# A change to a kernel

A Trainium2 kernel in Tile for eight cores. Each change is traced through the code before it is run; then its result is given, and at the end why.

## The inputs

From the reference program:

~~~python
D_MODEL = 1024
BATCH = 1
SEQ = 512
DEPTH = 2
CHUNK = 64
SC_WIDTH = D_MODEL // 2
SC_KERNEL = 3
GLA_HEADS = 4
GLA_DK = D_MODEL // 2 // GLA_HEADS
GLA_DV = D_MODEL // GLA_HEADS
GLA_RANK = 16
GLA_GATE_NORM = 16.0
CF_KERNEL = 31
MLP_HIDDEN = 4 * D_MODEL
EPS = 1e-6
GLA_KEY = GLA_HEADS * GLA_DK
GLA_VAL = GLA_HEADS * GLA_DV
AB_SPLIT = (SC_WIDTH, SC_WIDTH, SC_WIDTH, GLA_KEY, GLA_KEY, GLA_VAL, GLA_VAL, GLA_RANK)
AB_IN = sum(AB_SPLIT)
AB_MIX = SC_WIDTH + GLA_VAL
kernel_name = "hybrid_shortconv_gla_conformer_trunk"
_drawn_inputs = setup_float32
def setup_float32(seed: int = 0) -> dict:
    key = jax.random.key(0)
    ks = iter(jax.random.split(key, 32))
    ne = (DEPTH + 1) // 2
    no = DEPTH // 2
    D = D_MODEL
    def nrm(shape, scale):
        return jax.random.normal(next(ks), shape, jnp.float32) * scale
    def gain(shape):
        return 1.0 + nrm(shape, 0.02)
    return {
        "x": nrm((BATCH, SEQ, D), 1.0),
        "norm_mix_pre": gain((DEPTH, D)),
        "norm_mix_post": gain((DEPTH, D)),
        "norm_mlp_pre": gain((DEPTH, D)),
        "norm_mlp_post": gain((DEPTH, D)),
        "ab_w_in": nrm((ne, D, AB_IN), D ** -0.5),
        "gla_w_gk2": nrm((ne, GLA_RANK, GLA_KEY), GLA_RANK ** -0.5),
        "gla_b_gk2": nrm((ne, GLA_KEY), 0.01),
        "sc_w_conv": nrm((ne, SC_KERNEL, SC_WIDTH), SC_KERNEL ** -0.5),
        "gla_norm_g": gain((ne, GLA_DV)),
        "ab_w_out": nrm((ne, AB_MIX, D), AB_MIX ** -0.5),
        "cf_w_pw1": nrm((no, D, 2 * D), D ** -0.5),
        "cf_b_pw1": nrm((no, 2 * D), 0.01),
        "cf_w_dw": nrm((no, CF_KERNEL, D), CF_KERNEL ** -0.5),
        "cf_b_dw": nrm((no, D), 0.01),
        "cf_ln_g": gain((no, D)),
        "cf_ln_b": nrm((no, D), 0.01),
        "cf_w_pw2": nrm((no, D, D), D ** -0.5),
        "cf_b_pw2": nrm((no, D), 0.01),
        "mlp_w1": nrm((DEPTH, D, MLP_HIDDEN), D ** -0.5),
        "mlp_w2": nrm((DEPTH, MLP_HIDDEN, D), MLP_HIDDEN ** -0.5),
    }
def setup_float32(seed=0):
    import zlib
    import numpy as np
    out = dict(_drawn_inputs(seed))
    spreads = {}
    factors = {'norm_mix_post': 2.914,
     'norm_mlp_pre': 3.347,
     'norm_mlp_post': 10.866,
     'gla_b_gk2': 8.0,
     'gla_norm_g': 5.177,
     'cf_b_pw1': 8.0,
     'cf_b_dw': 5.486,
     'cf_ln_g': 24.762,
     'cf_ln_b': 49.831,
     'cf_b_pw2': 35.471}
    for name, (base, spread) in spreads.items():
        noise = np.random.default_rng([zlib.crc32(name.encode()), seed]).standard_normal(out[name].shape)
        drawn = base * np.exp(spread * noise) if base else spread * noise
        out[name] = __import__('jax').numpy.asarray(drawn.astype(out[name].dtype))
    for name, factor in factors.items():
        out[name] = (out[name] * factor).astype(out[name].dtype)
    return out
def setup_inputs():
    return {k: jnp.asarray(v).astype(jnp.bfloat16) for k, v in setup_float32(0).items()}
~~~

## The kernel

This version passes the check below. Parts that the changes do not touch are left out, as marked.

~~~python
import numpy as np
import concourse.tile as tile
import concourse.bass as bass
from concourse import mybir
from concourse.libnrt import PhysicalAddress, get_dma_mask_from_physical, logical_to_physical_core_id
BF = mybir.dt.bfloat16
F32 = mybir.dt.float32
A = mybir.ActivationFunctionType
Op = mybir.AluOpType
ALL = [list(range(8))]
EPS = 1e-6
def input_shard_spec():
    m = ("core_a", "core_b", "hbm")
    return {
        "mlp_w1": (None, None, m),
        "cf_w_dw": (None, None, m),
        "cf_b_dw": (None, m),
    }
def kernel(tc, ins, outs):
    nc = tc.nc
    class Pinned:
        def __init__(self, eng):
            self.eng = eng
        def __getattr__(self, nm):
            f = getattr(self.eng, nm)
            def call(*a, **k):
                return tc.keep_in_program_order(f(*a, **k))
            return call
    V, S, P, T = Pinned(nc.vector), Pinned(nc.scalar), Pinned(nc.gpsimd), Pinned(nc.tensor)
# ... lines 30 to 52 left out
    with contextlib.ExitStack() as st:
        sb = st.enter_context(tc.sbuf_pool(name="sb", bufs=1))
        pm = st.enter_context(tc.psum_pool(name="pm", bufs=4))
        px = st.enter_context(tc.psum_pool(name="px", bufs=2))
        py = st.enter_context(tc.psum_pool(name="py", bufs=1))
        alias = {"hf1": "hf0", "hf2": "hf0", "xrow": "sg", "oall": "w_p2", "ud0": "rdst2", "ud1": "rdst3", "ud2": "rsrc2", "ud3": "rsrc3", "xc": "of", "sig": "sg", "EqR": "rdst2", "RB2": "rdst3", "ksb": "rsrc2", "kd": "rsrc3", "E2": "Ek", "gsb": "odst0", "gcl": "D", "dgr":"odst1", "xt": "rsrc0", "onesf": "rdst0", "r2b": "junk", "us": "of"}
        def tl(name, shape, dt=BF):
            return sb.tile(shape, dt, name=alias.get(name, name))
        def mm_bank(name="mm"):
            return pm.tile([128, 512], F32, name="mm")
        L = nc.sync
        G = nc.gpsimd
        identf = tl("identf", [128, 128], F32)
        S.dma_start(out=identf[:], in_=ident_d[:])
        vrA = tl("vrA", [8, 128])
        S.dma_start(out=vrA[:], in_=ins["norm_mix_pre"][0:1, :].rearrange("l (c p) -> (l c) p", p=128))
# ... lines 69 to 75 left out
        def gate(t, src):
            if src is not None:
                P.tensor_copy(t, src)
        def wcols(name, off, n, mul, src=None):
            t = tl(name, [128, 8, n])
            gate(t[0:1, 0, 0:1], src)
            L.dma_start(out=t[:], in_=w_in[:, bass.ds(j * mul + off, n)].rearrange("(k p) c -> p k c", p=128))
            return t
# ... lines 84 to 104 left out
        G.dma_start(out=foldf[:], in_=fold_d[:])
        fold = tl("fold", [128, 32])
        for nm, r0 in (("norm_mix_pre", 0), ("norm_mix_post", 16), ("norm_mlp_pre", 32), ("norm_mlp_post", 48)):
            G.dma_start(out=vr[r0:r0 + 16, :], in_=ins[nm][:, :].rearrange("l (c p) -> (l c) p", p=128))
# ... lines 109 to 120 left out
        w_p2 = tl("w_p2", [128, 8, 1024])
        def load_w1(l, src=None):
            for k in range(0, 8, 4):
                gate(w1[l][0:1, k, 0:1], src)
                L.dma_start(out=w1[l][:, k:k + 4], in_=ins["mlp_w1"][l, k * 128:(k + 4) * 128].rearrange("(k p) c -> p k c", p=128))
        def load_w2(src, k):
            gate(w2[0][0:1, k, 0:1], src)
            L.dma_start(out=w2[0][:, k:k + 2], in_=ins["mlp_w2"][0, bass.ds(pid * 512 + k * 128, 256), :].rearrange("(k p) c -> p k c", p=128))
# ... lines 129 to 135 left out
        w2r = [0, 0, 0, 0]
        def load_w2f(cnt, src):
            w2v = ins["mlp_w2"][1].rearrange("(r h p) c -> h p r c", h=4, p=128)
            for _ in range(cnt):
                hb, nm, n, i0, i1 = w2q.pop(0)
                if i0 == 0:
                    w2t[nm] = tl(nm, [128, n, 1024])
                t = w2t[nm]
                gate(t[0:1, i0, 0:1], src)
                r = w2r[hb]
                L.dma_start(out=t[:, i0:i1], in_=w2v[hb, :, r:r + i1 - i0])
                for i in range(i0, i1):
                    w2f[hb, r + i - i0] = t[:, i]
                w2r[hb] += i1 - i0
        def load_p1(src, h):
            gate(w_p1[0:1, h, 0, 0:1], src)
            L.dma_start(out=w_p1[:, h], in_=ins["cf_w_pw1"][0, :, bass.ds(pid * 128 + h * 1024, 128)].rearrange("(k p) c -> p k c", p=128))
        def load_p2(src, k0, k1):
            for k in range(k0, k1, 2):
                gate(w_p2[0:1, k, 0:1], src)
                L.dma_start(out=w_p2[:, k:k + 2], in_=ins["cf_w_pw2"][0, k * 128:(k + 2) * 128].rearrange("(k p) c -> p k c", p=128))
# ... lines 157 to 179 left out
        ssq = tl("ssq", [128, 3], F32)
        def warm(n, rhs=None):
            d = mm_bank()
            for _ in range(n):
                T.matmul(d[:], lhsT=onesd[:], rhs=wz[:] if rhs is None else rhs, start=True, stop=True)
        V.tensor_copy(ident[:], identf[:])
        warm(3)
        vpa = px.tile([128, 16], BF, name="sm")
# ... lines 188 to 191 left out
        KK = tl("KK", [128, 4, 4, 64])
        V.memset(KK[:], 0.0)
        at = tl("at", [128, 2, 128])
        V.memset(at[:], 0.0)
        up = tl("up", [128, 30 + 512])
        V.memset(up[:, 0:30], 0.0)
        vec = tl("vec", [128, 128], F32)
        vecb = tl("vecb", [128, 32])
        def bc(col, n=8, w=64):
            return vec[:, col:col + n].unsqueeze(2).broadcast_to([128, n, w])
        def bca(w):
            return veca[:, 0:8].unsqueeze(2).broadcast_to([128, 8, w])
# ... lines 204 to 206 left out
        RB = tl("RB", [128, 258], F32)
# ... lines 208 to 211 left out
        hr = hT[:, :, 2:258]
        def proj(o, w, c0=0, n=128, rhs=None, ks=range(8)):
            for k in ks:
                T.matmul(o, lhsT=w[:, k, c0:c0 + n], rhs=(hr if rhs is None else rhs)[:, k], start=(k == 0), stop=(k == 7), skip_group_check=True)
            return o
        lr_ps = mm_bank()[:, 0:32].rearrange("p (q c) -> p q c", q=2)
        rb_ps = mm_bank()[:, 0:256]
        lrt = tl("lrt", [128, 2, 16])
        tps = []
        for q in range(2):
            S.activation(junk[:], xt[:, q], A.Square, accum_out=ssq[:, q:q + 1])
            tp = px.tile([128, 8, 128], BF, name="sm")
# ... lines 224 to 226 left out
            warm(2)
        S.activation(rs[:, 0:2], ssq[:, 0:2], A.Ln, scale=1.0 / 1024, bias=eps[:])
        S.activation(rs[:, 0:2], rs[:, 0:2], A.Exp, scale=-0.5)
        def evac(q, a, b):
            V.tensor_tensor(out=hT[:, a:b, 2 + q * 128:2 + (q + 1) * 128], in0=tps[q][:, a:b], in1=veca[:, a:b].unsqueeze(2).broadcast_to([128, b - a, 128]), op=Op.mult)
# ... lines 232 to 236 left out
        lrp = px.tile([16, 256], BF, name="sm")
        for q in range(2):
            for k in range(8):
                T.matmul(lr_ps[:, q], lhsT=hr[:, k, q * 128:(q + 1) * 128], rhs=w_lr[:, k], start=(k == 0), stop=(k == 7), skip_group_check=True)
            V.tensor_scalar(out=lrt[:, q], in0=lr_ps[:, q], scalar1=rs[:, q:q + 1], scalar2=None, op0=Op.mult)
            if q == 0:
                warm(1)
# ... lines 244 to 246 left out
        V.tensor_tensor(out=dgr[:], in0=identf[:].unsqueeze(1).broadcast_to([128, 2, 128]), in1=rs[:, 0:2].unsqueeze(2).broadcast_to([128, 2, 128]), op=Op.mult)
        vpb = px.tile([128, 2], BF, name="sm")
        T.transpose(vpb[:, 0:1], vrB[:], ident[0:1, 0:1])
        V.tensor_copy(veca[:, 8:9], vpb[:, 0:1])
        gk_ps = mm_bank()[:, 0:256]
        T.matmul(gk_ps, lhsT=wgk2[:], rhs=lrT[:], start=True, stop=True)
        T.matmul(rb_ps, lhsT=onesf[:, 0:128], rhs=dgr[:].rearrange("p q c -> p (q c)"), start=True, stop=True)
        t1 = tl("t1", [128, 256], F32)
        xg = tl("xg", [128, 256], F32)
        S.activation(t1[:], gk_ps, A.Abs, bias=veca[:, 8:9])
        V.tensor_scalar(out=xg[:], in0=gk_ps, scalar1=veca[:, 8:9], scalar2=-160.0, op0=Op.add, op1=Op.max)
        S.activation(t1[:], t1[:], A.Exp, scale=-1.0)
        S.activation(t1[:], t1[:], A.Ln, bias=1.0)
        S.copy(RB[:, 2:258], rb_ps)
        S.activation(junk[0:2], xh[:], A.Square, accum_out=ssq[0:2, 2:3])
        P.tensor_tensor(out=RB2[:], in0=RB[:], in1=RB[:], op=Op.mult)
        k_ps = proj(mm_bank()[:, 0:256], w_k)
        v_ps = mm_bank()[:].rearrange("p (b c) -> p b c", b=2)
        for tb in range(2):
            for k in range(8):
                T.matmul(v_ps[:, tb], lhsT=hr[:, k, tb * 128:(tb + 1) * 128], rhs=w_v[:, k], start=(k == 0), stop=(k == 7), skip_group_check=True)
        vsb = tl("vsb", [128, 2, 256])
        V.scalar_tensor_tensor(out=xg[:], in0=xg[:], scalar=0.0, in1=t1[:], op0=Op.min, op1=Op.subtract)
        ksb = tl("ksb", [128, 256])
        V.tensor_tensor_scan(out=Gt[:, 1:257], data0=onesf[:], data1=xg[:], initial=0.0, op0=Op.mult, op1=Op.add)
        ge16 = tl("ge16", [128, 1], F32)
        V.tensor_scalar(out=ge16[:], in0=Gt[:, 256:257], scalar1=1.0 / 16, scalar2=None, op0=Op.mult)
        V.tensor_tensor(out=ksb[:], in0=k_ps, in1=RB[:, 2:258], op=Op.mult)
        E2 = tl("E2", [128, 256], F32)
        S.activation(E2[:], Gt[:, 1:257], A.Exp, scale=-1.0 / 16, bias=ge16[:])
        kdE = tl("kdE", [128, 256])
        V.tensor_tensor(out=kdE[:], in0=ksb[:], in1=E2[:], op=Op.mult)
        S.activation(rs[0:2, 2:3], ssq[0:2, 2:3], A.Ln, scale=1.0 / 1024, bias=eps[0:2])
        S.activation(rs[0:2, 2:3], rs[0:2, 2:3], A.Exp, scale=-0.5)
        for tb in range(2):
            S.activation(vsb[:, tb], v_ps[:, tb], A.Copy, scale=rs[:, tb:tb + 1])
        q_ps = mm_bank()[:, 0:256]
        kdp = px.tile([128, 2, 128], BF, name="sm")
        for tb in range(2):
# ... lines 286 to 292 left out
        D = tl("D", [128, 256], F32)
        sm = tl("sm_", [128, 132], F32)
        V.tensor_tensor(out=D[:].rearrange("p (m i) -> p m i", i=16), in0=Gm, in1=ref.unsqueeze(2).broadcast_to([128, 16, 16]), op=Op.subtract)
        kdET = tl("kdET", [128, 2, 128])
        V.tensor_copy(kdET[:], kdp[:])
        s_ps = py.tile([128, 256], F32, name="acc1")
# ... lines 299 to 305 left out
        def c44(x):
            return x.unsqueeze(2).broadcast_to([128, 4, 4])
        def s4(o):
            return sm[:, o:o + 16].rearrange("p (c s) -> p c s", c=4)
        V.tensor_tensor(out=s4(0), in0=refc, in1=c44(gs), op=Op.subtract)
        V.tensor_tensor(out=s4(16), in0=c44(ge), in1=refc, op=Op.subtract)
        Sout = tl("Sout", [128, 256])
        V.tensor_copy(Sout[:], s_ps[:])
        V.tensor_copy(sm[:, 48:64], ref)
        V.tensor_tensor(out=sm[:, 128:132], in0=ge, in1=gs, op=Op.subtract)
        V.tensor_tensor(out=sm[:, 64:128].rearrange("p (c s r) -> p c s r", c=4, s=4), in0=refc.unsqueeze(3).broadcast_to([128, 4, 4, 4]), in1=refc.unsqueeze(2).broadcast_to([128, 4, 4, 4]), op=Op.subtract)
        V.tensor_scalar(out=sm[:, 64:128], in0=sm[:, 64:128], scalar1=0.0, scalar2=None, op0=Op.min)
        V.memset(sm[:, 32:48], 0.0)
        S.activation(sm[:], sm[:], A.Exp, scale=1.0 / 16)
        S.activation(Eq[:], D[:], A.Exp, scale=1.0 / 16)
        er, el, erX, ec = sm[:, 0:16], sm[:, 16:32], sm[:, 48:64], sm[:, 128:132]
        dfac = sm[:, 64:128].rearrange("p (c s r) -> p c s r", c=4, s=4)
        def sub(x):
            return x[:].rearrange("p (m i) -> p m i", i=16)
        def b16(x):
            return x.unsqueeze(2).broadcast_to([128, 16, 16])
        kk = tl("kk", [128, 256])
        V.tensor_tensor(out=kk[:], in0=ksb[:], in1=Ek[:], op=Op.mult)
        kd = tl("kd", [128, 256])
        V.tensor_tensor(out=sub(kd), in0=sub(kk), in1=b16(el), op=Op.mult)
        kk4 = kk[:].rearrange("p (c s i) -> p c s i", c=4, s=4)
        g_ps = [mm_bank()[:, 0:256], mm_bank()[:, 0:256]]
        gsb = tl("gsb", [128, 2, 256], F32)
        gcl = tl("gcl", [128, 256], F32)
        sgt = tl("sgt", [128, 2, 256], F32)
        def gate_half(b):
            V.tensor_tensor(out=gsb[:, b], in0=g_ps[b], in1=RB[:, 2:258], op=Op.mult)
            V.tensor_scalar(out=gcl[:], in0=gsb[:, b], scalar1=-40.0, scalar2=None, op0=Op.max)
            S.activation(sgt[:, b], gcl[:], A.Exp, scale=-1.0)
            S.activation(sgt[:, b], sgt[:, b], A.Ln, bias=1.0)
            S.activation(sgt[:, b], sgt[:, b], A.Exp, scale=-1.0)
        proj(g_ps[0], w_g, 0)
        vps = px.tile([128, 128], BF, name="sm")
        T.transpose(vps[:], vr[:], ident[:])
        S.copy(vec[:], vps[:])
        S.copy(vecb[:], vps[:, 96:128])
        gate_half(0)
        qq = tl("qq", [128, 256])
        EqR = tl("EqR", [128, 256], F32)
        V.tensor_tensor(out=EqR[:], in0=Eq[:], in1=RB[:, 2:258], op=Op.mult)
        V.scalar_tensor_tensor(out=qq[:], in0=q_ps, scalar=float(128 ** -0.5), in1=EqR[:], op0=Op.mult, op1=Op.mult)
        kdp = px.tile([128, 2, 128], BF, name="sm")
# ... lines 353 to 356 left out
        tph = px.tile([128, 8, 2], BF, name="sm")
# ... lines 358 to 360 left out
        V.scalar_tensor_tensor(out=hT[:, :, 0:2], in0=tph[:], scalar=flags[:, 0:1], in1=bca(2), op0=Op.mult, op1=Op.mult)
        qb = tl("qb", [128, 256])
        V.tensor_tensor(out=sub(qb), in0=sub(qq), in1=b16(er), op=Op.mult)
        dg3 = tl("dg3", [128, 3, 128])
        Srx = tl("Srx", [128, 8, 256])
        with tc.collective(replica_groups=ALL, shared_outs=[Srx[:]], sems=1) as cc:
            inc = cc.remote_dma_broadcast_einops(Srx[:], Sout[:], remote_sem=cc.sems[0], repeat="R p f -> S p R f")
            qx = tl("qx", [128, 256])
            for s in range(4):
                if s == 1:
                    w_sb = wcols("w_sb", 512, 128, 128, Sout[0:1, 0:1])
                    for c0, c1 in ((0, 1), (1, 3)):
                        gate(w_o[0:1, c0, 0:1], Sout[0:1, 0:1])
                        src = ins["ab_w_out"][0, bass.ds(j * 128, 128), :].rearrange("(k p) c -> p k c", p=128) if c0 == 0 else ins["ab_w_out"][0, bass.ds(j * 256 + 512, 256), :].rearrange("(k p) c -> p k c", p=128)
                        L.dma_start(out=w_o[:, c0:c1], in_=src)
                P.tensor_tensor(out=KK[:, s, :, 0:16 * (s + 1)].rearrange("p c (s i) -> p c s i", i=16), in0=kk4[:, :, 0:s + 1],
# ... lines 377 to 396 left out
        HV = (slice(0, 4), slice(4, 8))
        def bk(r, n=4):
            return r[:].unsqueeze(1).broadcast_to([128, n, 64])
        def prep(gcol):
            S.activation(sqx[:], xres[:], A.Square)
            S.mul(xb2[:], xres[:], 2.0)
            if gcol is not None:
                V.tensor_tensor(out=xg2[:], in0=xres[:], in1=bc(gcol), op=Op.mult)
        def prep_pe():
            ps = px.tile([128, 64], F32, name="sm")
            for k in range(8):
                T.matmul(ps[:], lhsT=onesd[:], rhs=sqx[:, k], start=(k == 0), stop=(k == 7))
            S.copy(sx2[:], ps[:])
        e4 = tl("e4", [128, 2, 64], F32)
        def norms(ys2, gpost, gpre, homog, early):
            ps1 = px.tile([128, 64], F32, name="sm")
            if homog:
                T.matmul(ps1[:], lhsT=identf[:], rhs=e4[:, 0], start=True, stop=False)
            for a, b, y in ys2:
                if b == 8:
# ... lines 417 to 420 left out
                V.tensor_tensor(out=ygg[:, a:b], in0=yg[:, a:b], in1=bc(gpre + a, b - a), op=Op.mult)
                if early:
                    (P if a < 6 else V).tensor_tensor(out=st2[:, a:b, 0], in0=xb2[:, a:b], in1=yg[:, a:b], op=Op.mult)
                    if a < 6:
                        S.activation(st2[:, a:b, 1], yg[:, a:b], A.Square)
                for k in range(a, b):
                    T.matmul(ps1[:], lhsT=onesd[:], rhs=sq[:, k], start=(k == 0 and not homog), stop=(k == 7))
            if homog:
                S.activation(lg[:], ps1[:], A.Ln)
            else:
                S.activation(lg[:], ps1[:], A.Ln, bias=eps[:])
            S.activation(r1[:], lg[:], A.Exp, scale=-0.5)
            S.activation(r1q[:], lg[:], A.Exp, scale=-1.0)
            if early:
                S.activation(st2[:, 6:8, 1], yg[:, 6:8], A.Square)
        def stat_mm(ps2, a, b):
            for k in range(a, b):
                T.matmul(ps2[:], lhsT=onesd[:], rhs=st2[:, k], start=(k == 0), stop=(k == 7))
        def stat_sum(ps2):
            V.tensor_tensor(out=m1[:], in0=ps2[:, 0], in1=r1[:], op=Op.mult)
            V.tensor_tensor(out=m2[:], in0=ps2[:, 1], in1=r1q[:], op=Op.mult)
            V.tensor_tensor(out=m1[:], in0=m1[:], in1=sx2[:], op=Op.add)
            V.tensor_tensor(out=m1[:], in0=m1[:], in1=m2[:], op=Op.add)
        Sb = tl("Sb", [128, 3, 256])
        u02 = mm_bank()[:].rearrange("p (b c) -> p b c", b=2)
        u1 = mm_bank()[:, 0:256]
        T.matmul(u02[:, 0], lhsT=kdT[0:64, 0], rhs=vsb[0:64, 0], start=True, stop=True, skip_group_check=True)
        T.matmul(u1, lhsT=kdT[64:128, 0], rhs=vsb[64:128, 0], start=True, stop=True, skip_group_check=True)
        T.matmul(u02[:, 1], lhsT=kdT[0:64, 1], rhs=vsb[0:64, 1], start=True, stop=True, skip_group_check=True)
        at_ps = px.tile([128, 2, 64], F32, name="sm")
        for c in range(4):
            pb = (c % 2) * 64
            for s in range(4):
                T.matmul(at_ps[pb:pb + 64, c // 2, s * 16:(s + 1) * 16], lhsT=KK[:, s, c], rhs=qq[:, c * 64 + s * 16:c * 64 + (s + 1) * 16], start=True, stop=True)
        sx = proj(mm_bank()[:, 0:258], w_sx, rhs=hT)
        sxs = tl("sxs", [128, 258], F32)
        S.copy(Sb[:, 0], u02[:, 0])
        gate_half(1)
        for h in range(2):
            hp = slice(h * 64, h * 64 + 64)
            V.tensor_tensor(out=at[hp, :, hp], in0=at_ps[hp], in1=tri[hp].unsqueeze(1).broadcast_to([64, 2, 64]), op=Op.mult)
        Sin = tl("Sin", [128, 256])
        V.tensor_scalar(out=Sin[:], in0=Srx[:, bass.ds(vj, 1), :].rearrange("p a f -> p (a f)"), scalar1=flags[:, 0:1], scalar2=None, op0=Op.mult)
        V.scalar_tensor_tensor(out=Sb[:, 1], in0=Sb[:, 0], scalar=ec[:, 1:2], in1=u1, op0=Op.mult, op1=Op.add)
        V.scalar_tensor_tensor(out=Sb[:, 2], in0=Sb[:, 1], scalar=ec[:, 2:3], in1=u02[:, 1], op0=Op.mult, op1=Op.add)
        sc_ps = mm_bank()[:, 0:258]
        proj(sc_ps, w_sc, rhs=hT, ks=range(6))
        o_ps = [py.tile([128, 256], F32, name=f"acc{b}") for b in range(2)]
        for b in range(2):
            for tb in range(2):
                T.matmul(o_ps[b][:, tb * 128:(tb + 1) * 128], lhsT=vsb[:, tb, b * 128:(b + 1) * 128], rhs=at[:, tb], start=(tb == 0), stop=False, skip_group_check=True)
                for c in (2 * tb, 2 * tb + 1):
                    if c:
                        T.matmul(o_ps[b][:, c * 64:(c + 1) * 64], lhsT=Sb[:, c - 1, b * 128:(b + 1) * 128], rhs=qb[:, c * 64:(c + 1) * 64], start=False, stop=False, skip_group_check=True)
        load_w1(0, Srx[0:1, 0, 0:1])
        load_w2(Srx[0:1, 0, 0:1], 0)
        sg = tl("sg", [128, 2, 256], F32)
        for b in range(2):
            if b:
                for i in range(3):
                    P.tensor_scalar(out=dg3[:, i], in0=ident[:], scalar1=vec[:, 91 + i:92 + i], scalar2=None, op0=Op.mult)
            P.tensor_tensor(out=sg[:, b], in0=gsb[:, b], in1=sgt[:, b], op=Op.mult)
        V.tensor_tensor(out=sxs[:], in0=sx, in1=RB2[:], op=Op.mult)
        for b in range(2):
            T.matmul(o_ps[b][:], lhsT=Sin[:, b * 128:(b + 1) * 128], rhs=qx[:], start=False, stop=True, skip_group_check=True)
        sc = proj(sc_ps, w_sc, rhs=hT, ks=range(6, 8))
        osq = tl("osq", [128, 2, 256])
        of = tl("of", [128, 2, 256], F32)
# ... lines 489 to 491 left out
        for b in range(2):
            V.scalar_tensor_tensor(out=of[:, b], in0=o_ps[b][:], scalar=vec[:, 88 + b:89 + b], in1=sg[:, b], op0=Op.mult, op1=Op.mult)
        V.tensor_tensor(out=cx[:], in0=sc, in1=sxs[:], op=Op.mult)
        sb_ps = mm_bank()[:, 0:256]
        proj(sb_ps, w_sb, ks=range(4))
        oms = px.tile([128, 256], F32, name="sm")
# ... lines 498 to 500 left out
        orr = tl("orr", [128, 256], F32)
        S.activation(orr[:], oms[:], A.Ln, bias=eps[:])
        S.activation(orr[:], orr[:], A.Exp, scale=-0.5)
        ya = mm_bank()[:, 0:256]
        for i in range(3):
            T.matmul(ya, lhsT=dg3[:, i], rhs=cx[:, i:i + 256], start=(i == 0), stop=(i == 2))
        sbs = tl("sbs", [128, 256], F32)
        V.tensor_tensor(out=sbs[:], in0=sb_ps, in1=RB[:, 2:258], op=Op.mult)
        ys = tl("ys", [128, 3, 256])
        V.tensor_tensor(out=ys[:, 1], in0=of[:, 0], in1=orr[:], op=Op.mult)
        V.tensor_tensor(out=ys[:, 0], in0=ya, in1=sbs[:], op=Op.mult)
        V.tensor_tensor(out=ys[:, 2], in0=of[:, 1], in1=orr[:], op=Op.mult)
        nag = [0]
        def fused(ys2, gpost, gpre, gnext, nwarm, homog, loads, extra=lambda: None, early=None):
            n = nag[0]
            nag[0] += 1
            kp = ((0, 1), (1, 3), (3, 5), (5, 8)) if early else ((0, 1), (1, 3), (3, 8))
            hs = tl(f"hs{n}", [128, 8, 64])
            hfa = tl(f"hf{n}", [128, 8 * 8 * 64])
            hf = [(a, b, hfa[:, a * 512:b * 512].rearrange("p (r k t) -> p r k t", r=8, k=b - a)) for a, b in kp]
            outs_ = [hfa[:]]
            if early:
                r2b = tl("r2b", [128, 8, 64], F32)
                outs_.append(r2b[:])
            def stats():
                ps2 = px.tile([128, 2, 64], F32, name="sm")
                stat_mm(ps2, 0, 8)
                stat_sum(ps2)
            def update():
                V.tensor_tensor(out=tb_[:], in0=yg[:], in1=bk(r1, 8), op=Op.mult)
                V.tensor_tensor(out=xres[:], in0=xres[:], in1=tb_[:], op=Op.add)
            with tc.collective(replica_groups=ALL, shared_outs=outs_, sems=len(kp) + (1 if early else 0)) as cc:
                norms(ys2, gpost, gpre, homog, early)
                incs = []
                for i, (a, b) in enumerate(kp):
                    if i == len(kp) - 1:
                        P.tensor_tensor(out=zz[:, a:b], in0=ygg[:, a:b], in1=bk(r1, b - a), op=Op.mult)
                for i, (a, b) in enumerate(kp):
                    if i < len(kp) - 1:
                        V.tensor_tensor(out=zz[:, a:b], in0=ygg[:, a:b], in1=bk(r1, b - a), op=Op.mult)
                    V.tensor_tensor(out=hs[:, a:b], in0=zz[:, a:b], in1=xg2[:, a:b], op=Op.add)
                    incs.append(cc.remote_dma_broadcast_einops(hf[i][2], hs[:, a:b], remote_sem=cc.sems[i], repeat="R p k t -> S p R k t"))
                if early:
                    stats()
                    S.activation(r2[:], m1[:], A.Ln, bias=eps[:])
                    S.activation(r2[:], r2[:], A.Exp, scale=-0.5)
                    inc = cc.remote_dma_broadcast_einops(r2b[:], r2[:], remote_sem=cc.sems[-1], repeat="R p t -> S p R t")
                    S.preload_act_table_set("sigmoid_and_others")
                    loads(r2[0:1, 0:1])
                    update()
                else:
                    V.tensor_tensor(out=st2[:, :, 0], in0=xb2[:], in1=yg[:], op=Op.mult)
                    S.activation(st2[:, :, 1], yg[:], A.Square)
                warm(nwarm, sq[:].rearrange("p k t -> p (k t)"))
                extra()
                if not early:
                    loads(hs[0:1, 7, 0:1])
                for i, (a, b, dst) in enumerate(hf):
                    cc.wait_inc(cc.sems[i], incs[i], acquire=[dst])
                    if early:
                        early(hf[i])
                if early:
                    cc.wait_inc(cc.sems[-1], inc, acquire=[r2b[:]])
            def after():
                if not early:
                    stats()
                    S.activation(e4[:], m1[:].unsqueeze(1).broadcast_to([128, 2, 64]), A.Square, scale=EPS ** 0.5, bias=eps15[:])
                    if gnext is not None:
                        update()
                if gnext is not None:
                    prep(gnext)
            return (r2b if early else hf), after
        PIECES = ((0, 4), (4, 6), (6, 7), (7, 8))
        def reduce_scatter(make, loads):
            accs = [py.tile([128, 4, 64], F32, name=f"acc{h}") for h in range(2)]
            src = [tl(f"rsrc{i}", [128, 8, b - a, 64]) for i, (a, b) in enumerate(PIECES)]
            dst = [tl(f"rdst{i}", [128, 8, b - a, 64]) for i, (a, b) in enumerate(PIECES)]
            with tc.collective(replica_groups=ALL, shared_outs=[d[:] for d in dst], sems=len(PIECES)) as cc:
                incs = []
                for i, (a, b) in enumerate(PIECES):
                    for cb in range(a, b):
                        if cb == 0:
                            pre = [mm_bank(), mm_bank()]
                            for hbs in (range(3), range(3, 4)):
                                for q in range(2):
                                    make(q, pre[q], hbs)
                        elif cb > 1:
                            ps = mm_bank()
                            make(cb, ps, range(4))
                        if cb < 2:
                            ps = pre[cb]
                        o, pv = src[i][:, :, cb - a], ps[:].rearrange("p (s t) -> p s t", s=8)
                        if cb % 2:
                            S.copy(o, pv)
                        else:
                            V.tensor_copy(o, pv)
                    incs.append(cc.remote_dma_broadcast_einops(dst[i][:], src[i][:], remote_sem=cc.sems[i], rearrange="R p S c t -> S p R c t"))
                loads(src[-1][0:1, 0, 0, 0:1])
                for i, (a, b) in enumerate(PIECES):
                    cc.wait_inc(cc.sems[i], incs[i], acquire=[dst[i][:]])
                    if i >= 2:
                        accs.append(pm.tile([128, 4, 64], F32, name="mm"))
                    for r in range(8):
                        T.matmul(accs[i][:, 0:b - a], lhsT=ident[:], rhs=dst[i][:, r], start=(r == 0), stop=(r == 7), skip_group_check=True)
            return [(a, b, accs[i][:, 0:b - a]) for i, (a, b) in enumerate(PIECES)]
        def hidden(l, hf, after, sent=None):
            u = sb.tile([128, 4, 512], BF, name="u")
            banks = [mm_bank() for _ in range(4)]
            for a, b, src in hf:
                if b == 8:
                    after()
                for hb in range(4):
                    for k in range(a, b):
                        T.matmul(banks[hb][:], lhsT=w1[l][:, k, hb * 128:(hb + 1) * 128], rhs=src[:, :, k - a, :], start=(k == 0), stop=(k == 7))
            for hb in range(4):
                ur = sb.tile([128, 512], F32, name="ur", bufs=2)
                for t in ((0, 512),) if hb < 3 else ((0, 256), (256, 512)):
                    t = slice(*t)
                    S.activation(ur[:, t], banks[hb][:, t], A.Relu)
                    V.tensor_tensor(out=u[:, hb, t], in0=ur[:, t], in1=ur[:, t], op=Op.mult)
                if sent is not None:
                    sent(hb, u[:, hb])
            return u
        def mlp(l, hf, after, loads):
            u = hidden(l, hf, after)
            def make(cb, ps, hbs):
                if cb == 2:
                    prep_pe()
                for hb in hbs:
                    T.matmul(ps[:], lhsT=w2[l][:, hb, cb * 128:(cb + 1) * 128], rhs=u[:, hb], start=(hb == 0), stop=(hb == 3))
            return reduce_scatter(make, loads)
        def mlp_rows(hf, after):
            ud = [tl(f"ud{i}", [128, 8, 64]) for i in range(4)]
            yps = [py.tile([128, 256], F32, name=f"acc{q}") for q in range(2)]
            with tc.collective(replica_groups=ALL, shared_outs=[x[:] for x in ud], sems=4) as cc:
                incs = []
                def sent(hb, uu):
                    incs.append(cc.remote_dma_broadcast_einops(ud[hb][:], uu.rearrange("p (s t) -> p s t", s=8), remote_sem=cc.sems[hb], rearrange="R p S t -> S p R t"))
                u = hidden(1, hf, after, sent)
                load_w2f(len(w2q), u[0:1, 3, 511:512])
                for hb in range(4):
                    cc.wait_inc(cc.sems[hb], incs[hb], acquire=[ud[hb][:]])
                    for q in range(2):
                        for r in range(8):
                            for ch in range(2):
                                T.matmul(yps[q][64 * ch:64 * ch + 64, :], lhsT=ud[hb][:, r], rhs=w2f[hb, r][:, 512 * ch + 256 * q:512 * ch + 256 * q + 256],
                                         start=(hb == 0 and r == 0), stop=(hb == 3 and r == 7), skip_group_check=True, tile_position=(0, 64 * ch))
            return yps
        xrp = px.tile([128, 8, 64], BF, name="sm")
        for k in range(8):
            T.transpose(xrp[:, k], xr[:, k * 128:(k + 1) * 128], ident[0:64, 0:64])
        accs = [py.tile([128, 4, 2, 32], F32, name=f"acc{h}") for h in range(2)]
        OP = ((0, 4), (4, 6), (6, 8))
# ... lines 654 to 657 left out
        with tc.collective(replica_groups=ALL, shared_outs=[d[:] for d in odst], sems=3) as cc:
            incs = []
            for i, (a, b) in enumerate(OP):
                for c0 in range(a, b, 2):
                    ps = mm_bank()
                    for c in range(2):
                        for w in (1, 0, 2):
                            T.matmul(ps[:, c * 256:(c + 1) * 256], lhsT=w_o[:, w, (c0 + c) * 128:(c0 + c + 1) * 128], rhs=ys[:, w], start=(w == 1), stop=(w == 2))
                    pv = ps[:].rearrange("p (c s t) -> p c s t", c=2, s=8)
                    ov = osrc[i][:, :, c0 - a:c0 - a + 2].rearrange("p s c t -> p c s t")
                    if c0 in (2, 6):
                        S.copy(ov, pv)
                    else:
                        V.tensor_copy(ov, pv)
                    if c0 == 0:
                        V.tensor_tensor(out=xg2[:], in0=xres[:], in1=bc(32), op=Op.mult)
                    if c0 == 2:
                        S.mul(xb2[:], xres[:], 2.0)
                incs.append(cc.remote_dma_broadcast_einops(odst[i][:], osrc[i][:], remote_sem=cc.sems[i], rearrange="R p S c t -> S p R c t"))
            prep_pe()
            warm(2)
            for i, (a, b) in enumerate(OP):
                cc.wait_inc(cc.sems[i], incs[i], acquire=[odst[i][:]])
                for h in range(2):
                    for r in range(4):
                        T.matmul(accs[a // 4][:, a % 4:a % 4 + b - a, h], lhsT=ident[:], rhs=odst[i][:, 4 * h + r], start=(r == 0), stop=(r == 3), skip_group_check=True)
                if i == 0:
                    warm(2)
        load_w2(odst[2][0:1, 0, 0, 0:1], 2)
        def loads(src):
            load_p1(src, 0)
            load_p1(src, 1)
            load_p2(src, 0, 8)
            load_w1(1, src)
        hf, after = fused([(a, b, accs[a // 4][:, a % 4:a % 4 + b - a].rearrange("p c h t -> p c (h t)")) for a, b in OP], 16, 32, 8, 8, False, loads)
        diag = tl("diag", [128, 31, 32])
        pairm = tl("pairm", [128, 128], F32)
        grow = tl("grow", [128, 512])
        bp2 = tl("bp2", [1, 1024])
        def after_diag():
            after()
            P.tensor_copy(fold[:], foldf[:])
            P.tensor_tensor(out=diag[:], in0=fold[:].unsqueeze(1).broadcast_to([128, 31, 32]), in1=vecb[:, 1:32].unsqueeze(2).broadcast_to([128, 31, 32]), op=Op.mult)
            P.dma_start(out=pairm[:], in_=pair_d[:])
            for ch in range(2):
                P.dma_start(out=grow[64 * ch:64 * ch + 64, :], in_=ins["norm_mlp_post"][1:2, ch * 512:(ch + 1) * 512].broadcast_to([64, 512]))
            P.dma_start(out=bp2[:], in_=ins["cf_b_pw2"][:, :])
        ysum = mlp(0, hf, after_diag, lambda src: load_w2f(1, src))
        ups = []
        def pw1(piece):
            a, b, src = piece
            if not a:
                ups.extend((mm_bank(), mm_bank()))
            for q in (1, 0):
                for k in range(a, b):
                    T.matmul(ups[q][:], lhsT=w_p1[:, q, k], rhs=src[:, :, k - a, :], start=(k == 0), stop=(k == 7))
        r2b, after = fused(ysum, 48, 8, 40, 9, True, lambda src: load_w2f(5, src), early=pw1)
        sig = tl("sig", [128, 2, 8, 32], F32)
        late = after
        def tv(ps, h):
            return ps[:].rearrange("p (r h t) -> p h r t", r=8, h=2)[:, h]
        cps = [mm_bank() for _ in range(4)]
        cev = tl("cev", [128, 4, 512])
        dsrc = tl("dsrc", [128, 8, 2, 32])
        ddst = tl("ddst", [128, 8, 64])
        with tc.collective(replica_groups=ALL, shared_outs=[ddst[:]], sems=1) as cc:
            us = tl("us", [128, 2, 8, 32], F32)
            for h in range(2):
                V.tensor_tensor(out=sig[:, h], in0=tv(ups[1], h), in1=r2b[:, :, 32 * h:32 * h + 32], op=Op.mult)
                S.activation(sig[:, h], sig[:, h], A.Sigmoid, bias=vec[:, 95:96])
            for h in range(2):
                V.tensor_tensor(out=us[:, h], in0=tv(ups[0], h), in1=r2b[:, :, 32 * h:32 * h + 32], op=Op.mult)
                V.scalar_tensor_tensor(out=up[:, 30 + 256 * h:286 + 256 * h].rearrange("p (r t) -> p r t", t=32), in0=us[:, h], scalar=vec[:, 94:95], in1=sig[:, h], op0=Op.add, op1=Op.mult)
            S.preload_act_table_set("natural_log_exp_and_others")
            late()
            dps = [py.tile([128, 256], F32, name=f"acc{h}") for h in range(2)]
            for h in range(2):
                hc = slice(256 * h, 256 * h + 256)
                for t in range(31):
                    for g in range(4):
                        c = t % 4
                        T.matmul(cps[g][32 * c:32 * c + 32, hc], lhsT=diag[32 * g:32 * g + 32, t, :], rhs=up[32 * g:32 * g + 32, t + 256 * h:t + 256 * h + 256],
                                 start=(t < 4), stop=(t >= 27), skip_group_check=True, tile_position=(32 * g, 32 * c))
                for g in range(4):
                    if g % 2:
                        S.copy(cev[:, g, hc], cps[g][:, hc])
                    else:
                        V.tensor_copy(cev[:, g, hc], cps[g][:, hc])
            prep_pe()
            for h in range(2):
                for g in range(4):
                    T.matmul(dps[h][32 * g:32 * g + 32, :], lhsT=fold[:], rhs=cev[:, g, 256 * h:256 * h + 256], start=True, stop=True, skip_group_check=True, tile_position=(0, 32 * g))
            V.tensor_scalar(out=dsrc[:, :, 0], in0=dps[0][:].rearrange("p (s t) -> p s t", s=8), scalar1=vec[:, 96:97], scalar2=None, op0=Op.add)
            S.activation(dsrc[:, :, 1], dps[1][:].rearrange("p (s t) -> p s t", s=8), A.Identity, bias=vec[:, 96:97])
            inc = cc.remote_dma_broadcast_einops(ddst[:], dsrc[:].rearrange("p s h t -> p s (h t)"), remote_sem=cc.sems[0], rearrange="R p S t -> S p R t")
            load_w2f(9, dsrc[0:1, 0, 0, 0:1])
            cc.wait_inc(cc.sems[0], inc, acquire=[ddst[:]])
        xo_ps = mm_bank()
        for cb in range(8):
            ch = cb // 4
            T.matmul(xo_ps[64 * ch:64 * ch + 64, (cb % 4) * 128:(cb % 4) * 128 + 128], lhsT=xres[:, cb], rhs=identf[:], start=True, stop=True, skip_group_check=True, tile_position=(0, 64 * ch))
        xrow = tl("xrow", [128, 512], F32)
        S.copy(xrow[:], xo_ps[:])
        warm(2)
        mu = px.tile([128, 64], F32, name="sm")
        for k in range(8):
            T.matmul(mu[:], lhsT=onesd[:], rhs=ddst[:, k], start=(k == 0), stop=(k == 7))
        vps_ = px.tile([128, 64], F32, name="sm")
        for h in range(2):
            S.activation(sq[:, HV[h]], ddst[:, HV[h]], A.Square)
            for k in range(4 * h, 4 * h + 4):
                T.matmul(vps_[:], lhsT=onesd[:], rhs=sq[:, k], start=(k == 0), stop=(k == 7))
        mu2 = tl("mu2", [128, 64], F32)
        mus = tl("mus", [128, 64], F32)
        V.tensor_copy(mus[:], mu[:])
        V.tensor_tensor(out=mu2[:], in0=mus[:], in1=mus[:], op=Op.mult)
        xc = tl("xc", [128, 8, 64], F32)
        V.tensor_tensor(out=xc[:, HV[0]], in0=ddst[:, HV[0]], in1=bk(mus), op=Op.subtract)
        V.tensor_tensor(out=mu2[:], in0=vps_[:], in1=mu2[:], op=Op.subtract)
        V.tensor_scalar(out=mu2[:], in0=mu2[:], scalar1=0.0, scalar2=None, op0=Op.max)
        V.tensor_tensor(out=xc[:, HV[1]], in0=ddst[:, HV[1]], in1=bk(mus), op=Op.subtract)
        rl = tl("rl", [128, 64], F32)
        S.activation(rl[:], mu2[:], A.Ln, bias=eps[:])
        S.activation(rl[:], rl[:], A.Exp, scale=-0.5)
        V.tensor_tensor(out=xc[:, HV[0]], in0=xc[:, HV[0]], in1=bc(64, 4), op=Op.mult)
        P.tensor_tensor(out=xc[:, HV[1]], in0=xc[:, HV[1]], in1=bc(68, 4), op=Op.mult)
        accs = [py.tile([128, 4, 64], F32, name=f"acc{h}") for h in range(2)]
        for c in range(8):
            T.matmul(accs[c // 4][:, c % 4], lhsT=bp2[:, c * 128:(c + 1) * 128], rhs=ones1[:], start=(c % 4 == 0), stop=False, skip_group_check=True)
        warm(10)
        sl = tl("sl", [128, 8, 64])
        for h in range(2):
            V.tensor_tensor(out=xc[:, HV[h]], in0=xc[:, HV[h]], in1=bk(rl), op=Op.mult)
            V.tensor_tensor(out=xc[:, HV[h]], in0=xc[:, HV[h]], in1=bc(72 + 4 * h, 4), op=Op.add)
            S.activation(sl[:, HV[h]], xc[:, HV[h]], A.Silu)
            for c in range(8):
                for k in range(4 * h, 4 * h + 4):
                    T.matmul(accs[c // 4][:, c % 4], lhsT=w_p2[:, k, c * 128:(c + 1) * 128], rhs=sl[:, k], start=False, stop=(k == 7), skip_group_check=True)
        S.preload_act_table_set("natural_log_exp_and_others")
        r1r = tl("r1r", [128, 1], F32)
        def rows():
            yt = mm_bank()
            rp = px.tile([128, 1], F32, name="sm")
            for ch in range(2):
                T.matmul(rp[64 * ch:64 * ch + 64], lhsT=r1[0:1, :], rhs=identf[0:1, 0:1], start=True, stop=True, skip_group_check=True, tile_position=(0, 64 * ch))
            for cb in range(8):
                ch = cb // 4
                T.matmul(yt[64 * ch:64 * ch + 64, (cb % 4) * 128:(cb % 4) * 128 + 128], lhsT=yg[:, cb], rhs=ident[:], start=True, stop=True, skip_group_check=True, tile_position=(0, 64 * ch))
            V.tensor_copy(r1r[:], rp[:])
            V.scalar_tensor_tensor(out=xrow[:], in0=yt[:], scalar=r1r[:], in1=xrow[:], op0=Op.mult, op1=Op.add)
        hf, after = fused([(4 * i, 4 * i + 4, x[:]) for i, x in enumerate(accs)], 24, 40, None, 8, False, lambda src: load_w2f(3, src), rows)
        yps = mlp_rows(hf, after)
        sqr = tl("sqr", [128, 512])
        ss = tl("ss", [128, 2], F32)
        rr = tl("rr", [128, 1], F32)
        ygr = tl("ygr", [128, 512], F32)
        sps = px.tile([128, 1], F32, name="sm")
        T.matmul(sps[:], lhsT=e4[0:1].rearrange("p a t -> p (a t)"), rhs=identf[0:1, 0:1], start=True, stop=False)
        for q in range(2):
            S.activation(sqr[:, q * 256:(q + 1) * 256], yps[q][:], A.Square, accum_out=ss[:, q:q + 1])
# ... lines 818 to 823 left out
        with tc.collective(replica_groups=ALL, shared_outs=[oall[:]], sems=2) as cc:
            for h in range(2):
                V.scalar_tensor_tensor(out=oall[:, h, 0], in0=ygr[:, h * 256:(h + 1) * 256], scalar=rr[:], in1=xrow[:, h * 256:(h + 1) * 256], op0=Op.mult, op1=Op.add)
            for arm in tc.SwitchCoreId([mybir.EngineType.Pool], n=512):
                rank = arm.logical % 8
# ... lines 829 to 832 left out
                for h in range(2):
                    if rank:
                        cc.remote_dma(oall[:, h, rank], oall[:, h, 0], remote_sem=cc.sems[h], pid=cores[0].pnc, routing_id=arm.pa.rid, dma_engine_mask=masks[rank])
                    else:
                        cc.wait_inc(cc.sems[h], sum(bin(m).count("1") for m in masks[1:]), acquire=[oall[:, h, 1:8]])
        for h in range(2):
            for ch in range(2):
                for q in range(2):
                    p0 = ch * 64 + q * 32
                    c0 = ch * 512 + h * 256
                    (L if q else nc.scalar).dma_start(out=out[0, q * 256:(q + 1) * 256, c0:c0 + 256].rearrange("(r t) c -> t r c", t=32), in_=oall[p0:p0 + 32, h])
~~~

## The check

Each version is built for the chip and then run in the instruction-level simulator with its race detector on. The run must end, and the outputs must be finite and agree with the reference within bounds. A version can fail by a data race, a semaphore race, a deadlock, NaN or inf, wrong values, a read of memory that it has not written, or a refusal by the build. The simulator fills memory that was never written with NaN and refuses most reads of bytes that still belong to an earlier tile. Tile gives a tile its slot at its first write; tiles of one tag take their slots in the order in which the code first writes them, while other ready work may be reordered; a deadlock over slots is found when the kernel is built.

## Change 1, to the kernel above

~~~diff
--- before.py
+++ after.py
@@ -711,13 +711,13 @@
             for q in (1, 0):
                 for k in range(a, b):
                     T.matmul(ups[q][:], lhsT=w_p1[:, q, k], rhs=src[:, :, k - a, :], start=(k == 0), stop=(k == 7))
-        r2b, after = fused(ysum, 48, 8, 40, 9, True, lambda src: load_w2f(5, src), early=pw1)
+        r2b, after = fused(ysum, 48, 8, 40, 4, True, lambda src: load_w2f(5, src), early=pw1)
         sig = tl("sig", [128, 2, 8, 32], F32)
         late = after
         def tv(ps, h):
             return ps[:].rearrange("p (r h t) -> p h r t", r=8, h=2)[:, h]
-        cps = [mm_bank() for _ in range(4)]
-        cev = tl("cev", [128, 4, 512])
+        cps = [[mm_bank()[:].rearrange("p (g t) -> p g t", g=2) for _ in range(2)] for _ in range(2)]
+        cev = tl("cev", [128, 2, 4, 256])
         dsrc = tl("dsrc", [128, 8, 2, 32])
         ddst = tl("ddst", [128, 8, 64])
         with tc.collective(replica_groups=ALL, shared_outs=[ddst[:]], sems=1) as cc:
@@ -732,21 +732,17 @@
             late()
             dps = [py.tile([128, 256], F32, name=f"acc{h}") for h in range(2)]
             for h in range(2):
-                hc = slice(256 * h, 256 * h + 256)
                 for t in range(31):
                     for g in range(4):
                         c = t % 4
-                        T.matmul(cps[g][32 * c:32 * c + 32, hc], lhsT=diag[32 * g:32 * g + 32, t, :], rhs=up[32 * g:32 * g + 32, t + 256 * h:t + 256 * h + 256],
+                        T.matmul(cps[h][g // 2][32 * c:32 * c + 32, g % 2], lhsT=diag[32 * g:32 * g + 32, t, :], rhs=up[32 * g:32 * g + 32, t + 256 * h:t + 256 * h + 256],
                                  start=(t < 4), stop=(t >= 27), skip_group_check=True, tile_position=(32 * g, 32 * c))
-                for g in range(4):
-                    if g % 2:
-                        S.copy(cev[:, g, hc], cps[g][:, hc])
-                    else:
-                        V.tensor_copy(cev[:, g, hc], cps[g][:, hc])
+                V.tensor_copy(cev[:, h, 0:2], cps[h][0])
+                S.copy(cev[:, h, 2:4], cps[h][1])
             prep_pe()
             for h in range(2):
                 for g in range(4):
-                    T.matmul(dps[h][32 * g:32 * g + 32, :], lhsT=fold[:], rhs=cev[:, g, 256 * h:256 * h + 256], start=True, stop=True, skip_group_check=True, tile_position=(0, 32 * g))
+                    T.matmul(dps[h][32 * g:32 * g + 32, :], lhsT=fold[:], rhs=cev[:, h, g], start=True, stop=True, skip_group_check=True, tile_position=(0, 32 * g))
             V.tensor_scalar(out=dsrc[:, :, 0], in0=dps[0][:].rearrange("p (s t) -> p s t", s=8), scalar1=vec[:, 96:97], scalar2=None, op0=Op.add)
             S.activation(dsrc[:, :, 1], dps[1][:].rearrange("p (s t) -> p s t", s=8), A.Identity, bias=vec[:, 96:97])
             inc = cc.remote_dma_broadcast_einops(ddst[:], dsrc[:].rearrange("p s h t -> p s (h t)"), remote_sem=cc.sems[0], rearrange="R p S t -> S p R t")
~~~

### Trace

1. The diff in order.
   - The `nwarm` argument of the early `fused` goes from 9 to 4. It touches one "mm" tile inside `warm`.
   - `cps` goes from four flat [128, 512] banks, one per `g`, to `cps[h][p]`: two banks per `h`, each viewed as [128, 2, 256].
   - `cev` goes from [128, 4, 512] to [128, 2, 4, 256], same name.
   - The output of the depthwise matmul goes from `cps[g][32c.., hc]` to `cps[h][g // 2][32c.., g % 2]`. Start, stop and tile position are kept, and `hc` is dropped.
   - Eight evacuations of 256 columns become four of 512: `V` takes pair 0 and `S` takes pair 1.
   - The fold matmul reads `cev[:, h, g]`.

2. `nwarm` = 4. `warm` writes `d` with `start=True, stop=True` on every trip, and nothing reads `d`. Four trips instead of nine leave the same single tile of the tag written once or more. No value depends on the count; it is settled as timing only.

3. PSUM slots. Do the new tiles need more banks? `pm` has `bufs=4`, `px` 2, and `py` has names acc0 and acc1 with one each: 4 + 2 + 2 = 8 banks. `cps` is still four "mm" tiles of 128 × 512 fp32 = 2 KiB. Two slots may still be held by `ups` until `us` and `sig` are made. First writes now run `cps[0][0]`, `cps[0][1]` (at h=0), then `cps[1][0]`, `cps[1][1]` (at h=1), which is the order of the calls. No reader of `ups` waits on `cps`, so no slot cycle forms.

4. `cev` bytes and coverage. Old: 4 × 512 × 2 = 4096 bytes per partition. New: 2 × 4 × 256 × 2 = 4096, so nothing grows. `cev[:, 0, 0:2]` is written by V and `cev[:, 0, 2:4]` by S; h=1 likewise. The fold reads `cev[:, h, g]` for h in 0..1 and g in 0..3, shape [128, 256], all eight blocks covered. The bank view `p (g t)` with g=2 gives [128, 2, 256], equal to the copy's shape. Name and operands agree.

5. Evacuation against matmul banks. V reads `cps[0][0]` and S reads `cps[0][1]`: different banks, so the two readers do not meet. The h=1 matmuls go to `cps[1][*]`, two further tiles. VectorE and ScalarE may read PSUM and write bf16 to SBUF. The separation here is by whole banks.

6. The accumulation groups. Does any new pair of open groups share a bank and quadrant? Take h=0, quadrant c=0 (partitions 0-31), bank `cps[0][0]`.
   - t=0, g=0: `start=True`, columns 0-255, partitions 0-31. Bits of the bank × quadrant 0 are cleared, then those of columns 0-255 set.
   - t=0, g=1: `start=True`, columns 256-511, the same partitions. The Trainium skill's PSUM page states that a first matmul clears the bits of the whole 2 KiB bank over each quadrant it writes. So the bits of columns 0-255 are cleared while the g=0 group is still open.
   - t=4, g=0: `start=False`. Bits of columns 0-255 are clear, so the tap-4 product overwrites the tap-0 product. It sets the bits again.
   - t=4, g=1: bits of columns 256-511 are set, so it adds.
   - t=28: both add; c=0 ends with taps 4, 8, …, 28 for g=0 and 0, 4, …, 28 for g=1.

7. The other quadrants and pairs. c=3: t=3 with g=0, then g=1, both start; t=7 overwrites g=0; the last is t=27. Bank `cps[0][1]` does the same with g=2 losing to g=3, and h=1 repeats it. So g=0 and g=2 lose taps 0, 1, 2 and 3 out of 31, for half of this core's 128 channels, in every column. `skip_group_check=True` means that no group check stops it. In the version before, each bank held one `g`, and h=1 started only after h=0's group had received its last tap.

8. Row tiles. Does the queue order of TensorE order these writes? g=0 has `tile_position=(0, 32c)` and lhsT from partitions 0-31; g=1 has `(32, 32c)` and partitions 32-63. They are issued next to each other, t=0 g=0 then t=0 g=1, to one bank and one quadrant. The Trainium skill's TensorE page says that matmuls in different row groups run concurrently, starting about 4 ns apart. The PSUM page says that different row tiles may not access one PSUM bank at the same time, and that two such writes into one bank × quadrant raise the collision error at 4 or more fp32 columns. Here each has 256 columns.

9. What could order that pair? Both are on the same engine, and Tile gives two TensorE instructions of one tile queue order only, which does not suffice across row tiles. No semaphore stands between them, and `T` is only pinned to program order. Old code gave each `g`, and so each row tile, its own bank; `u02` and `u1` likewise keep rows 0-63 and 64-127 in separate banks. The hunk removes that separation in `cps`, for 31 taps × 2 halves × 2 pairs.

10. Whether other row-tile pairs meet: g=1 and g=2 lie in different banks, and consecutive t with the same g change the column tile and stay in one row tile. t=0 g=1 followed by t=1 g=0 uses different row tiles again in `cps[0][0]`, in quadrants 0 and 1. The conflict of step 8 stands regardless of this pair.

11. Weighing. Two faults come from one packing. The collision of row tiles is present from the second matmul of the first tap and is unordered on every schedule; a race detector that counts PSUM bank conflicts meets it during the run. The lost taps are equally certain, but show only when outputs are compared, after the run. If the detector does not model row tiles running together, the result is finite and wrong. The forecast is a PSUM bank conflict first, with wrong values as the fallback.

Verdict before the run: it fails with a data race (chance of passing: 3 in 100).

### Result

The version failed with a data race.

~~~text
concourse.bass_interp.WorkerRaceCondition: Worker process crashed during simulation: 2 (exit code 1), 3 (exit code 1), 4 (exit code 1), 5 (exit code 1), 6 (exit code 1), 7 (exit code 1), 8 (exit code 1)
Worker 2 raised bass_rust.PsumBankConflict: PSUM bank conflict (core 1): PE WRITE(mm_1060) and the earlier PE WRITE(mm_1060) both use PSUM bank 2, partitions 0-31, and nothing orders them: the earlier instruction is PE instruction #806 and engine PE is only synchronized with PE instructions through #804. PSUM collision: two Tensor Engine matmuls from different row tiles (stationary operands at SBUF partitions 0 and 32, tiling mode 32x32) write the same PSUM bank quadrant (partitions 0-31 and 0-31) without ordering. The PE array runs different row tiles of one tiling mode concurrently; on trn2  [cut]
Prior Instruction I-1084 :  PE Matmult wait:S[DVE_88]>=123 out=[dt.float32@mm_1060_set:[[512, 32], [1, 256]]] in=[dt.bfloat16@up_213_set:[[542, 32], [1, 256]], dt.bfloat16@diag_753_set:[[992, 32], [1, 32]]] start_tensor_calc=True stop_tensor_calc=False tile_size=(32, 32) tile_position=(0, 0) ldweights=False  layer=timed_kernel
Current Instruction I-1085 :  PE Matmult out=[dt.float32@mm_1060_set+256:[[512, 32], [1, 256]]] in=[dt.bfloat16@up_213_set+17344:[[542, 32], [1, 256]], dt.bfloat16@diag_753_set+31744:[[992, 32], [1, 32]]] start_tensor_calc=True stop_tensor_calc=False tile_size=(32, 32) tile_position=(32, 0) ldweights=False  layer=timed_kernel
Prior Instruction Traceback:
File "kernel.py", line 738, in kernel
T.matmul(cps[h][g // 2][32 * c:32 * c + 32, g % 2], lhsT=diag[32 * g:32 * g + 32, t, :], rhs=up[32 * g:32 * g + 32, t + 256 * h:t + 256 * h + 256],
File "kernel.py", line 27, in call
return tc.keep_in_program_order(f(*a, **k))
~~~

## Trying a fix

Steps 8 and 9 found it: I-1084, row tile 0 (g=0), and I-1085, row tile 32 (g=1, offset +256), share `mm_1060`, bank 2, unordered. One bank per `g` removes this and step 6's lost taps; four 512-column copies remain.

~~~diff
--- before.py
+++ after.py
@@ -717,5 +717,5 @@
         def tv(ps, h):
             return ps[:].rearrange("p (r h t) -> p h r t", r=8, h=2)[:, h]
-        cps = [[mm_bank()[:].rearrange("p (g t) -> p g t", g=2) for _ in range(2)] for _ in range(2)]
+        cps = [mm_bank()[:].rearrange("p (h t) -> p h t", h=2) for _ in range(4)]
         cev = tl("cev", [128, 2, 4, 256])
         dsrc = tl("dsrc", [128, 8, 2, 32])
@@ -736,8 +736,11 @@
                     for g in range(4):
                         c = t % 4
-                        T.matmul(cps[h][g // 2][32 * c:32 * c + 32, g % 2], lhsT=diag[32 * g:32 * g + 32, t, :], rhs=up[32 * g:32 * g + 32, t + 256 * h:t + 256 * h + 256],
+                        T.matmul(cps[g][32 * c:32 * c + 32, h], lhsT=diag[32 * g:32 * g + 32, t, :], rhs=up[32 * g:32 * g + 32, t + 256 * h:t + 256 * h + 256],
                                  start=(t < 4), stop=(t >= 27), skip_group_check=True, tile_position=(32 * g, 32 * c))
-                V.tensor_copy(cev[:, h, 0:2], cps[h][0])
-                S.copy(cev[:, h, 2:4], cps[h][1])
+            for g in range(4):
+                if g % 2:
+                    S.copy(cev[:, :, g], cps[g])
+                else:
+                    V.tensor_copy(cev[:, :, g], cps[g])
             prep_pe()
             for h in range(2):
~~~

Each bank now receives one row tile. Its h=1 group starts after the h=0 group's last tap, and a start clears bits, not data, so one later copy can take both halves, as with `v_ps`. The tag still has four tiles, first written in call order, and `cev` keeps its size. The strided `cev[:, :, g]` output is new, but its shape matches [128, 2, 256] and the fold reads all eight blocks. The remaining risk is small. Chance of passing: 92 in 100.

The patched version passed the check.

The pass confirms that one bank per `g` is enough to keep different row tiles out of one bank and quadrant, where they need no ordering, and that the outputs stay within bounds; the version was not run on a chip. The patch cures the fault and keeps `nwarm` = 4, the new `cev` and four 512-column copies. It gives up the banks split by half: every copy now waits for the h=1 taps of its own bank, so an h=0 half can no longer be copied while those taps run. The likeness to `v_ps` lies in the two groups that share a bank one after the other: `v_ps` is read by one activation per half, not by one copy.

## Why change 1 failed

The rule that decides the case is that TensorE queue order does not order writes from different row tiles of one tiling mode into one PSUM bank and quadrant. It is stated on the Trainium skill's PSUM page, and the message repeats it. Before the change, `cps[g]` protected these lines with one bank per row tile. The fault is real on the chip too: that page reports error 1004 for such writes at 4 or more fp32 columns, and each here has 256.

The trace in hindsight. Steps 8 and 9 decided it: adjacent matmuls of different row tiles, one bank and quadrant, queue order only. The run settles step 11's doubt whether the detector models row tiles. Counting g=0 with g=1 and g=2 with g=3 at each tap, 31 taps × 2 halves × 2 pairs gives 124 such pairs. The second fault, of steps 6 and 7, follows from the rule on starts but was never shown by a run, as the first simulation stopped earlier. The patched version lacks it: each bank holds one `g`, and the h=0 group has received its last tap before the h=1 start clears the bits, which leaves the data for the later copy.

To carry over. When row-tiled matmuls are repacked into fewer PSUM banks, check that different row tiles never write the same bank and quadrant without ordering, and that no start there clears another open group's bits. Program order on TensorE covers neither.
